# A change to a kernel

A Trainium2 kernel in raw Bass. Each change is traced through the code before it is run; then its result is given, and at the end why.

## The inputs

From the reference program:

~~~python
D_MODEL = 1024
BATCH = 1
SEQ = 128
DEPTH = 2
DEC_BATCH = 1
DEC_SEQ = 512
PAST_LEN = 128
GRID_W = 64
N_MIXERS = 2
N_ATTN_LAYERS = (DEPTH + 1) // 2
N_SSM_LAYERS = DEPTH // 2
N_HEADS = 16
N_KV_HEADS = 4
HEAD_DIM = 64
Q_WIDTH = N_HEADS * HEAD_DIM
KV_WIDTH = N_KV_HEADS * HEAD_DIM
WINDOW = 128
BLOCK = 128
ROPE_BASE = 10000.0
SSM_WIDTH = D_MODEL
SSM_GROUP = 16
N_GROUPS = SSM_WIDTH // SSM_GROUP
STATE = 64
SSM_CHUNK = 128
D_FF = -(-8 * D_MODEL // (3 * 256)) * 256
DN_ALPHA = (2 * DEPTH) ** 0.25
DN_BETA = (8 * DEPTH) ** -0.25
LN_EPS = 1e-5
NEG_INF = -1e30
kernel_name = "hybrid_swa_s5_diffusion_step"
~~~

The reference program's inputs, by name, type and shape:

~~~text
x_prompt: float32 [1, 128, 1024]
x_sample: float32 [1, 512, 1024]
cache_k: float32 [1, 1, 128, 4, 64]
cache_v: float32 [1, 1, 128, 4, 64]
state_ssm_re: float32 [1, 1, 2, 64, 64]
state_ssm_im: float32 [1, 1, 2, 64, 64]
c: float32 [1, 1024]
c_ctx: float32 [1024]
w_ada: float32 [2, 1024, 6144]
b_ada: float32 [2, 6144]
ln_g: float32 [2, 2, 1024]
ln_b: float32 [2, 2, 1024]
w_qkv: float32 [1, 1024, 1536]
w_o: float32 [1, 1024, 1024]
attn_sink: float32 [1, 16]
ssm_w_in: float32 [1, 1024, 1024]
ssm_lam_re: float32 [1, 2, 64, 64]
ssm_lam_im: float32 [1, 2, 64, 64]
ssm_log_dt: float32 [1, 2, 64]
ssm_b_re: float32 [1, 2, 64, 64, 16]
ssm_b_im: float32 [1, 2, 64, 64, 16]
ssm_c_re: float32 [1, 2, 64, 16, 64]
ssm_c_im: float32 [1, 2, 64, 16, 64]
ssm_d: float32 [1, 1024]
ssm_w_glu: float32 [1, 1024, 2048]
ssm_w_out: float32 [1, 1024, 1024]
ffn_w1: float32 [2, 1024, 2816]
ffn_w3: float32 [2, 1024, 2816]
ffn_w2: float32 [2, 2816, 1024]
~~~

## The kernel

This version passes the check below. Parts that the changes do not touch are left out, as marked.

~~~python
from contextlib import ExitStack, nullcontext
import numpy as np
import concourse.bass as bass
from concourse import mybir
ACT = mybir.ActivationFunctionType
ALU = mybir.AluOpType
F32 = mybir.dt.float32
F32R = mybir.dt.float32r
P = 128
D = 1024
KT = D // P
CTX = 128
LAT = 512
TOK = CTX + LAT
HALF = TOK // 2
# ... lines 16 to 18 left out
HD = 64
GROUPS = 64
GCH = 16
STATE = 64
CHUNK = 8
NCHUNK = TOK // CHUNK
CCH = CTX // CHUNK
LCH = LAT // CHUNK
ALPHA = 4.0 ** 0.25
LN_EPS = 1e-5
SCALE = HD ** -0.5
NEG = -1e30
SLOTS = 4
# ... lines 32 to 34 left out
assert sum(_n for _, _n in PHASES) * P == FF
# ... lines 36 to 41 left out
BASE, COUNT = {}, {}
_at = 0
for _name, _n in STAGES:
    BASE[_name], COUNT[_name] = _at, _n
# ... lines 46 to 68 left out
def host_constants():
# ... lines 70 to 81 left out
    for p in range(P):
        axis, half, f = (p % HD) // 32, (p % 32) // 16, p % 16
# ... lines 84 to 88 left out
        self.eng, self.sem, self.n, self.i, self.per = eng, sem, 0, None, 0
# ... lines 90 to 100 left out
def hybrid_step(nc, I, O):
    ctx = ExitStack()
    with ctx:
        def psum(name, shape):
            return ctx.enter_context(nc.psum_tensor(name, shape, F32))
        def sem(name):
            return ctx.enter_context(nc.semaphore(name))
        top = [((nc.sbuf_base + 63) // 64) * 64]
        def place(name, shape, dt=F32, at=None):
            size = int(np.prod(shape[1:])) * 4
            size = (size + 31) // 32 * 32
            where = top[0] if at is None else at
            t = nc.alloc_sbuf_tensor_at(name, shape, dt, offset=where)
            if at is None:
                top[0] += size
            return t, where + size
        def sb(name, shape, dt=F32):
            return place(name, shape, dt)[0]
        X = sb("X", [P, KT, TOK])
# ... lines 120 to 122 left out
        IDENT = sb("IDENT", [P, P])
        MEANW = sb("MEANW", [P, P])
        ONE = sb("ONE", [P, 2])
        PV1 = sb("PV1", [P, P])
        PV2 = sb("PV2", [P, 56])
        MODS = sb("MODS", [P, 2, MODQ, 2])
# ... lines 129 to 134 stand in the diff
        MT = sb("MT", [P, 2, 2, P])
        XH = sb("XH", [P, KT, TOK], F32R)
        xl_at = top[0]
        XL = sb("XL", [P, KT, TOK], F32R)
        AR, AI = sb("AR", [P, 2, GROUPS]), sb("AI", [P, 2, GROUPS])
        H0, FINS = sb("H0", [P, 2, GROUPS]), sb("FINS", [P, 2, GROUPS])
        common_end = top[0]
# ... lines 142 to 144 left out
        HT, ffn_end = place("HT", [P, 2, TOK], at=e)
        ACC, e = place("ACC", [P, TOK], at=ffn_end - 4 * 4 * TOK)
        PIVOT, e = place("PIVOT", [P, TOK], at=e)
        SQA, _e = place("SQA", [P, 3, TOK], at=common_end + 12 * 4 * TOK)
        SQB, _e = place("SQB", [P, 3, TOK], at=xl_at + 4 * 4 * TOK)
        YT, e = place("YT", [P, 2, TOK], at=common_end + 2 * 4 * TOK)
        XM, e = place("XM", [P, 2, TOK], at=e)
        RSTD, e = place("RSTD", [P, TOK], at=e)
        RT, e = place("RT", [P, TOK], at=e)
        STD, ln_end = place("STD", [P, TOK], at=e)
# ... lines 155 to 161 left out
        S, e = place("S", [P, 8, 4 * P], at=e)
        PT, e = place("PT", [P, 4, 4, P], at=e)
        KN, _e = place("KN", [P, 2 * P], at=e - 4 * 2 * P)
# ... lines 165 to 172 left out
        Q1, _e = place("Q1", [P, CHUNK, 4, GCH], at=rows_at)
# ... lines 174 to 176 left out
        CT, e = place("CT", [P, 2, KT, P], at=e)
# ... lines 178 to 206 left out
        UT, _e = place("UT", [P, KT, TOK], at=common_end + 4 * KT * TOK)
# ... lines 208 to 210 left out
        BT, _e = place("BT", [P, 2, 8, 2, P], at=st_end)
# ... lines 212 to 217 left out
        B_SCR = nc.dram_tensor("b_scratch", (ITEMS, P, 8 * P), F32, kind="Internal").ap()
        C_SCR = nc.dram_tensor("c_scratch", (ITEMS, P, 8 * P), F32, kind="Internal").ap()
# ... lines 220 to 226 stand in the diff
        def halves(bank):
            return PS[:, bank:bank + 2, 0:HALF]
        def by_half(ap):
            return ap.rearrange("p (h t) -> p h t", h=2)
# ... lines 231 to 234 left out
        psum_free = sem("psum_free")
        silu_done = sem("silu_done")
        hid_hi = sem("hid_hi")
        hid_lo = sem("hid_lo")
# ... lines 239 to 244 stand in the diff
        attn_in = sem("attn_in")
        memset_done = sem("memset_done")
# ... lines 247 to 258 left out
        x_ready = sem("x_ready")
        xm_ready = sem("xm_ready")
# ... lines 261 to 271 stand in the diff
             "t", "kv", "qrot", "s", "max", "stat", "exp", "p", "tr", "pt", "pv", "oh", "ol")]
        ATTN_DMAS = 5
        (lam_in, ssm_in, ssm_a, ssm_v, ssm_t, bb_ready, g_ready, kern_ps, ks_copied, ks_ready, bp_ready, bt_ps, bt_ready,
# ... lines 275 to 281 left out
        u_out, u_in = [[sem(f"s5_u_{x}{half}") for half in range(2)] for x in ("out", "in")]
# ... lines 283 to 314 left out
        def load_turn(sp, name, i, first=False, after_ada=0):
# ... lines 316 to 328 left out
        def load_ada(sp, first, count, dense=None):
# ... lines 330 to 348 left out
        def split_hi(n, u, ada, first=False):
# ... lines 350 to 353 left out
        def split_lo(n, u):
            nc.vector.wait_ge(hi_ready, n + 1)
            nc.vector.tensor_tensor(WL[:, u], RAW[:, u], WH[:, u].bitcast(F32), ALU.subtract).then_inc(lo_ready, 1)
# ... lines 357 to 369 left out
        norm_after = [BASE["wo"] + 8, BASE["down02"] + 8, BASE["wout"] + 8, BASE["down12"] + 8]
        def pe_stage(pe, name, moving_h, moving_l, kt=KT, ready=None, count=0, paced=False):
            base = BASE[name]
            held = max(kt - 2, 0)
            normed = base + COUNT[name] in norm_after
# ... lines 375 to 381 left out
            def split_panel(n):
                if not isinstance(n, int) or n >= SLOTS:
                    pe.wait_ge(psum_free, n - SLOTS + 1)
                if item_in:
                    item = item_in.pop((n - base) % SLOTS, None)
                    if item is not None:
                        pe.wait_ge(ks_copied, 3 * item + 3)
                        pe.wait_ge(bt_ready, 2 * item + 2)
                pe.wait_ge(hi_ready, n + 1)
                pe.wait_ge(lo_ready, n + 1)
            if paced:
                for u in range(SLOTS):
                    split_panel(base + u)
                for k in range(held):
                    pe.wait_ge(ready, count + k + 1)
# ... lines 397 to 403 stand in the diff
                            pe.wait_ge(ready, count + k + 1)
                        tile(u, k)
                    if u == 0 and (name, 0) in ITEM_AT:
                        pe.wait_ge(psum_free, base)
# ... lines 408 to 414 stand in the diff
                ins.then_inc(pe_done, 1)
            def turn(i):
                for u in range(SLOTS):
                    if normed and u == 2:
                        pe.wait_ge(ln_pivot, norm_after.index(base + 8) + 1)
# ... lines 420 to 426 stand in the diff
                        pe_ssm_start(pe, u)
                    if isinstance(i, int) and u % 2 == 0:
                        pair = 2 * i + u // 2 + 1
                        if pair and (name, pair) in ITEM_AT:
                            pe.wait_ge(psum_free, base + 2 * pair + 2)
# ... lines 432 to 453 left out
        ADA_PARTS = [(0, 0, 2, 3, 0), (0, 2, 6, 7, 0), (1, 0, 2, 7, P), (1, 2, 6, 7, 0)]
# ... lines 455 to 463 left out
        def pool_ada(part):
            g = nc.gpsimd
            layer, first, end, bank, c0 = ADA_PARTS[part]
# ... lines 467 to 475 left out
            for s in range(2):
                for u in range(SLOTS):
                    row = (2 * u + s) * n
# ... lines 479 to 493 left out
        def pe_mods(pe, part):
            layer, first, end, bank, c0 = ADA_PARTS[part]
# ... lines 496 to 508 left out
        def pe_pivot(pe, q):
            pe.wait_ge(ln_sum, 2 * q + 1)
            for h in range(2):
                ins = nc.tensor.matmul(PS[:, 4 + h, 0:HALF], MEANW[:, :], ACC[:, HALF * h:HALF * h + HALF],
                                       start=True, stop=True)
            ins.then_inc(ln_mean, 1)
# ... lines 515 to 530 stand in the diff
        v_link = vchain.link
        def act_gated(name, func):
            base = BASE[name]
            def body(i, last):
                for c in range(2):
                    n = base + SLOTS * i + 2 * c
                    nc.scalar.wait_ge(pe_done, n + 1)
                    nc.scalar.activation(by_half(GT[:, c, :]), halves(4 * c), func).then_inc(silu_done, 1)
# ... lines 539 to 541 left out
                    nc.scalar.wait_ge(psum_free, n + 2)
                    nc.scalar.activation(HH[:, bass.ds(2 * i + c, 1), :].rearrange("p a t -> p (a t)"),
                                         HT[:, c, :], ACT.Copy).then_inc(hid_hi, 1)
# ... lines 545 to 547 left out
        def dve_gated(name, pairs_before):
            base = BASE[name]
# ... lines 550 to 570 left out
        def act_split_only(name):
            base = BASE[name]
# ... lines 573 to 579 left out
        def act_split_norm(name, q):
            a = nc.scalar
            base = BASE[name]
            more = base + COUNT[name] < PANELS
            def split(u):
# ... lines 585 to 591 stand in the diff
                if k >= 3:
                    a.wait_ge(ln_sqsum, 7 * q + k - 2)
                a.activation(squares(q)[:, k % 2 if k else 2, :], X[:, k, :], ACT.Square).then_inc(ln_sq, 1)
            for u in range(SLOTS):
                split_hi(base + u + SLOTS, u, ada=ada_before(name))
            a.wait_ge(memset_done, 3)
# ... lines 598 to 613 stand in the diff
            split(3)
            square(7)
        def stream_parts(permuted):
            if not permuted:
                return [(0, 0, slice(0, CTX), slice(0, CTX)), (1, 0, slice(CTX, HALF), slice(CTX, HALF)),
                        (1, 1, slice(0, HALF), slice(HALF, TOK))]
            return [(s, h, cs, h) for h in range(2) for s, cs in ((0, slice(0, CCH)), (1, slice(CCH, NCHUNK)))]
        def dve_residual(name, layer, gate):
            base = BASE[name]
            v = nc.vector
            def body(i, last):
                for u in range(SLOTS):
# ... lines 626 to 629 left out
                    for s, b, cols, where in stream_parts(layer == 1):
                        if layer == 0:
                            src, dst = PS[:, 2 * u + b, cols], tile[:, where]
                        else:
                            src = PS[:, 2 * u + b, 0:HALF].rearrange("p (t c) -> p t c", c=NCHUNK)[:, :, cols]
                            dst = tile[:, HALF * b:HALF * b + HALF].rearrange("p (t c) -> p t c", c=NCHUNK)[:, :, cols]
# ... lines 636 to 644 left out
        def dve_residual_norm(name, layer, gate, q):
            base = BASE[name]
            v = nc.vector
            more = base + COUNT[name] < PANELS
            def residual(k):
                v.wait_ge(pe_done, base + k + 1)
                col = MODS[:, layer, gate * KT + k, :]
                for s, b, cols, where in stream_parts(layer == 1):
                    if layer == 0:
                        src, dst = PS[:, 2 * (k % SLOTS) + b, cols], X[:, k, where]
                    else:
                        src = PS[:, 2 * (k % SLOTS) + b, 0:HALF].rearrange("p (t c) -> p t c", c=NCHUNK)[:, :, cols]
                        dst = X[:, k, HALF * b:HALF * b + HALF].rearrange("p (t c) -> p t c", c=NCHUNK)[:, :, cols]
                    ins = v.scalar_tensor_tensor(out=dst, in0=src, scalar=col[:, s:s + 1], in1=dst, op0=ALU.mult, op1=ALU.add)
                ins.then_inc(psum_free, 1)
            def add_to_sum(k):
# ... lines 661 to 667 stand in the diff
                v.wait_ge(ln_sqsum, 7 * q + k - 1) if 7 * q + k > 1 else None
                total = squares(q)[:, 2, :]
                v.tensor_tensor(total, total, squares(q)[:, k % 2, :], ALU.add).then_inc(ln_sqsum, 1)
            def split(u):
                if more:
# ... lines 673 to 716 stand in the diff
                for u in range(SLOTS):
                    n = base + SLOTS * i + u
                    nc.vector.wait_ge(pe_done, n + 1)
                    nc.vector.tensor_copy(by_half(dest[:, bass.ds(SLOTS * i + u, 1), :].rearrange("p a t -> p (a t)")),
                                          halves(2 * u)).then_inc(psum_free, 1)
# ... lines 722 to 724 left out
        def dve_mods(part):
            v = nc.vector
            layer, first, end, bank, c0 = ADA_PARTS[part]
# ... lines 728 to 736 left out
            v.tensor_tensor(MODS[:, layer, q], src, bias,
                            ALU.add).then_inc(mods_read, 1)
            v.wait_ge(mods_read, part + 1)
            for sixth in range(first, end):
# ... lines 741 to 743 left out
                if part and sixth % 3 == 1:
# ... lines 745 to 747 left out
                    v_link(v.tensor_tensor(shift, shift, FOLD[:, :, :], ALU.add))
                if sixth % 3 == 2:
                    v_link(v.tensor_scalar(cols, cols, 1.0 / ALPHA, None, ALU.mult))
        def perm_view(tile):
# ... lines 752 to 769 stand in the diff
            v = nc.vector
# ... lines 771 to 793 stand in the diff
            parts = []
            for s in range(2):
                if r == 1:
                    cols = slice(0, CTX) if s == 0 else slice(CTX, TOK)
# ... lines 798 to 803 left out
        def dve_normed(q, r, layer, shift):
            v = nc.vector
            def low(k):
                v.wait_ge(xm_ready, KT * r + k + 1)
                v.wait_ge(xh_ready, KT * r + k + 1)
                v.tensor_tensor(XL[:, k, :], XM[:, k % 2, :], XH[:, k, :].bitcast(F32), ALU.subtract).then_inc(xl_ready, 1)
            def scale(k):
                if k >= 2:
                    dve_norm_center(q, k)
                    v.wait_ge(xh_ready, KT * r + k - 1)
                    v.wait_ge(xm_ready, KT * r + k - 1)
                dve_norm_scale(q, k)
            scale(0)
            for k in range(KT):
                if k >= 2:
                    v.wait_ge(xl_ready, KT * r + k - 1)
                v.wait_ge(ln_y, KT * q + k + 1)
# ... lines 821 to 826 left out
                    low(0)
                if k < KT - 1:
# ... lines 829 to 834 stand in the diff
            for k in range(KT):
                a.wait_ge(ln_y, KT * q + k + 1)
                sc = MODS[:, layer, (shift + 1) * KT + k, :]
                sh = MODS[:, layer, shift * KT + k, :]
# ... lines 839 to 845 stand in the diff
                v.wait_ge(xh_ready, KT * r + k + 1)
                v.tensor_tensor(XL[:, k, :], XM[:, k % 2, :], XH[:, k, :].bitcast(F32), ALU.subtract).then_inc(xl_ready, 1)
            for k in range(KT):
# ... lines 849 to 853 left out
                for s in range(2):
                    cols = slice(0, CTX) if s == 0 else slice(CTX, TOK)
                    src, dst = X[:, k, cols], XM[:, k % 2, cols]
# ... lines 857 to 861 left out
        def act_high(r, k):
            a = nc.scalar
            a.wait_ge(xm_ready, KT * r + k + 1)
            a.activation(XH[:, k, :], XM[:, k % 2, :], ACT.Copy).then_inc(xh_ready, 1)
        def dve_norm_modulate(q, r, layer, shift):
            dve_norm(q)
# ... lines 868 to 875 stand in the diff
        HEADS_OF = [(j, h) for j in range(2) for h in range(2)]
# ... lines 877 to 882 left out
        def pe_attention_start(pe):
            pe.wait_ge(psum_free, qkv_end)
            pe.wait_ge(attn_in, 16 * ATTN_DMAS)
            t = lambda bank, col, src: nc.tensor.transpose(PS[:, bank, P * col:P * col + P], src, IDENT[:, :])
            for bank in range(2):
                for b in range(2):
                    for d in range(2):
                        c0 = CTX + P * (2 * bank + b)
# ... lines 891 to 925 left out
        def queries(block, B):
            first = 0 if block is None else block * P + CTX
# ... lines 928 to 1038 left out
        def pe_attention(pe):
            pe.wait_ge(att_kv, 5)
            pe_scores(pe, 0)
            for t, (block, B, pair) in enumerate(STEPS):
# ... lines 1043 to 1058 left out
                for k in range(kt):
                    val = VN[:, 0, :] if block is None else CV[:, :] if k == 0 else VN[:, first_key(block) + k, :]
                    for h in range(2):
                        c0 = P * B + HD * h
# ... lines 1063 to 1068 left out
        def complex_mult(eng, chn, out_re, out_im, ar, ai, br, bi, t1, t2, minus_bi=None):
# ... lines 1070 to 1075 left out
        def pool_ssm_start(g):
# ... lines 1077 to 1084 left out
            for r, nm in enumerate(("re", "im")):
                for d in range(2):
                    rows = slice(STATE * d, STATE * d + STATE)
# ... lines 1088 to 1098 left out
        def act_discretise():
            a = nc.scalar
            a.wait_ge(lam_in, 16 * LAM_DMAS)
            a.activation(LDT[:, :], LDT[:, :], ACT.Exp).then_inc(ssm_a, 1)
            a.wait_ge(ssm_v, 1)
            a.activation(MAG[:, :], ZR[:, :], ACT.Exp).then_inc(ssm_a, 1)
            a.wait_ge(ssm_v, 2)
            a.activation(SINH[:, :], ZI[:, :], ACT.Sin, scale=0.5).then_inc(ssm_a, 1)
            a.activation(SIN[:, :], ZI[:, :], ACT.Sin).then_inc(ssm_a, 1)
        def act_ssm_start(piece):
            a = nc.scalar
            if piece == 0:
                a.wait_ge(ssm_t, 1)
                a.activation(AC[:, :, :], PS[:, 0, 0:6 * GROUPS].rearrange("p (a g) -> p a g", g=GROUPS), ACT.Copy).then_inc(ssm_a, 1)
                return
# ... lines 1114 to 1120 stand in the diff
            a.activation(POWX[0:64, :, 1:10, :], POW[0:64], ACT.Copy).then_inc(ssm_a, 1)
            a.activation(POWX[0:64, :, 0, :], POW[0:64, :, 0, :], ACT.Copy).then_inc(ssm_a, 1)
            a.activation(POWX[64:P, :, 0:9, :], POW[64:P][:, :, ::-1, :], ACT.Copy).then_inc(ssm_a, 1)
            a.activation(POWX[64:P, :, 9, :], POW[64:P, :, 0, :], ACT.Copy).then_inc(ssm_a, 1)
        def dve_discretise():
# ... lines 1126 to 1129 left out
            v.wait_ge(ssm_a, 1)
# ... lines 1131 to 1187 left out
        def pool_inputs(g):
# ... lines 1189 to 1196 left out
            g.tensor_tensor(BB[:, 1], BB[:, 1], BW1[:, :, :], ALU.add).then_inc(bb_ready, 1)
            g.wait_ge(bb_ready, 1)
            g.wait_ge(ssm_a, 13)
            g.wait_ge(ssm_v, 5)
        def pe_ssm_start(pe, u):
            if u == 1:
                pe.wait_ge(psum_free, BASE["wo"] + 5)
                pe.wait_ge(ssm_v, 3)
                for r in range(6):
                    ins = nc.tensor.transpose(PS[:, 0, GROUPS * r:GROUPS * r + GROUPS], GM[:, r].rearrange("g d p -> g (d p)"),
# ... lines 1207 to 1217 stand in the diff
            T, slot, half = b // 2, b % 2, slice(64 * (b % 2), 64 * (b % 2) + 64)
            c = [CT[:, r, T, half].rearrange("p (g n) -> p g n", n=GCH).unsqueeze(1).to_broadcast([P, 10, 4, GCH]) for r in range(2)]
            pw = [POWX[:, r, :, 4 * b:4 * b + 4].unsqueeze(3).to_broadcast([P, 10, 4, GCH]) for r in range(2)]
            out = [G[:, slot, r].rearrange("p g k n -> p k g n") for r in range(2)]
            part = W1[:, :, :, :].rearrange("p g k n -> p k g n")
            if b == 0:
                v.wait_ge(bb_ready, 1)
                v.wait_ge(ssm_a, 13)
# ... lines 1226 to 1445 left out
        def dve_ssm():
# ... lines 1447 to 1456 left out
            def run(trips, first, n, count0):
                with loop(v, trips) as i:
                    for u in range(UN):
                        c = count0 + 4 * UN * i + 4 * u
                        s = first + UN * i + u
                        if n == 2:
                            last = both[:, :, bass.ds(s - 1, 1), :].rearrange("p a s (r g) -> p (a s) r g", r=2)
                            now = both[:, :, bass.ds(s, 1), :].rearrange("p a s (r g) -> p (a s) r g", r=2)
                        else:
                            last, now = ST[:, bass.ds(s - 1, 1)], ST[:, bass.ds(s, 1)]
# ... lines 1467 to 1471 left out
                        v.tensor_tensor(t2[:, :, ::-1, :], last, ai, ALU.mult).then_inc(scan_t, 1)
                        v.wait_ge(scan_t, c + 1)
                        v.tensor_tensor(now, now, t1, ALU.add).then_inc(scan_t, 1)
                        v.wait_ge(scan_t, c + 3)
                        v.tensor_tensor(now, now, t2, ALU.add).then_inc(scan_t, 1)
# ... lines 1477 to 1481 left out
            v.tensor_copy(FINS[:, :, :], ST[:, CCH, :, :]).then_inc(scan_done, 1)
# ... lines 1483 to 1485 left out
            for m in range(KT):
                v.wait_ge(gelu_hi, m + 1)
# ... lines 1488 to 1516 stand in the diff
            rows = [(0, 0, I["b_ada"].rearrange("l (q p) -> (l q) p", p=P)),
                    (0, 96, I["ln_g"].rearrange("l i (k p) -> (l i k) p", p=P)),
                    (1, 0, I["ln_b"].rearrange("l i (k p) -> (l i k) p", p=P)),
                    (1, 32, I["c_ctx"].rearrange("(k p) -> k p", p=P)),
# ... lines 1521 to 1524 left out
            sp.dma_start(IDENT[:, :], I["k_ident"]).then_inc(const_in, 16)
# ... lines 1526 to 1533 left out
            for name, _n in STAGES[2:]:
                if name == "glu":
                    load_turn(sp, name, 0)
                    load_ada(sp, ADA_SECOND, ADA - ADA_SECOND, dense=ADA_THIRD_AT)
                    load_outputs_matrices(sp)
                    for i in range(1, COUNT[name] // SLOTS):
# ... lines 1540 to 1552 stand in the diff
            for b in range(5):
                src = I["x_prompt"][0] if b == 0 else I["x_sample"][0][P * (b - 1):P * b, :]
                a.dma_start(XN[:, b, :], src).then_inc(x_in, 16)
            a.dma_start(MASK[:, :], I["k_masks"]).then_inc(attn_in, 16)
            a.dma_start(ROPE[:, 0, :], I["k_rope"][0]).then_inc(attn_in, 16)
            a.dma_start(ROPE[:, 1, :], I["k_rope"][1]).then_inc(attn_in, 16)
            a.dma_start(CK[:, :], I["cache_k"][0, 0].rearrange("s h d -> s (h d)")).then_inc(attn_in, 16)
            a.dma_start(CV[:, :], I["cache_v"][0, 0].rearrange("s h d -> s (h d)")).then_inc(attn_in, 16)
            a.dma_start(SINK[:, :], I["attn_sink"][0:1, :].to_broadcast([P, HEADS])).then_inc(sink_in, 16)
            a.wait_ge(sv_t, 1)
            a.activation(PV1[:, :], PS[:, 0, 0:P], ACT.Copy).then_inc(pv_ready, 1)
            a.activation(PV2[:, :], PS[:, 1, 0:56], ACT.Copy).then_inc(pv_ready, 1)
# ... lines 1565 to 1596 left out
                if ph < 2:
                    act_split_only(f"down1{ph}")
# ... lines 1599 to 1607 stand in the diff
            nc.vector.memset(ONE[:, :], 1.0).then_inc(memset_done, 1)
            nc.vector.memset(SC[:, :, :], 0.0).then_inc(memset_done, 1)
            v.wait_ge(const_in, 16)
            v.tensor_reduce(SUMS[:, :], IDENT[:, :].rearrange("p (u s) -> p s u", u=SLOTS)[:, 0:GCH, :],
                            mybir.AxisListType.X, ALU.add).then_inc(sums_ready, 1)
# ... lines 1613 to 1646 left out
                if ph < 2:
                    dve_residual(f"down1{ph}", 1, 5)
# ... lines 1649 to 1658 stand in the diff
            g.wait_ge(att_kv, 4)
            g.dma_start(O["new_k"][0, 0].rearrange("s h d -> s (h d)"), KN[:, :]).then_inc(kv_out, 16)
            g.dma_start(O["new_v"][0, 0].rearrange("s h d -> s (h d)"), VN[:, 0, :]).then_inc(kv_out, 16)
# ... lines 1662 to 1664 left out
            pool_inputs(g)
            for b in range(ITEMS):
# ... lines 1667 to 1672 stand in the diff
            pe.wait_ge(const_in, 16)
            nc.tensor.transpose(PS[:, 0, 0:P], SV[:, 0, :], IDENT[:, :])
            nc.tensor.transpose(PS[:, 1, 0:56], SV[0:56, 1, :], IDENT[0:56, 0:56]).then_inc(sv_t, 1)
# ... lines 1676 to 1697 left out
            pe.wait_ge(ssm_a, 9)
            pe_ffn(pe, 0, 1)
            pe_norm(pe, 1)
            pe_stage(pe, "win", XH, XL, ready=xl_ready, count=2 * KT, paced=True)
            pe_ssm(pe)
            pe_stage(pe, "glu", XH, XL, ready=gelu_lo, paced=True)
# ... lines 1704 to 1711 stand in the diff
    import concourse.bacc as bacc
    from concourse.bass_utils import run_bass_kernel_spmd
# ... lines 1714 to 1722 left out
~~~

## The check

Each version is built for the chip and then run in the instruction-level simulator with its race detector on. The run must end, and the outputs must be finite and agree with the reference within bounds. A version can fail by a data race, a semaphore race, a deadlock, NaN or inf, wrong values, a read of memory that it has not written, or a refusal by the build. The simulator fills memory that was never written with NaN and refuses most reads of bytes that still belong to an earlier tile.

## Change 1, to the kernel above

~~~diff
--- before.py
+++ after.py
@@ -129,6 +129,7 @@
         SC = sb("SC", [P, KT, QUAD])
         SUMS = sb("SUMS", [P, GCH])
         FOLD = sb("FOLD", [P, KT, 2])
+        NS = sb("NS", [P, 6, 5])
         rows_at = top[0]
         ROWS = sb("ROWS", [P, SLOTS * P])
         mt_at = top[0]
@@ -220,7 +221,9 @@
         M_SCR = nc.dram_tensor("m_scratch", (2, 2, SLOTS, MODQ * P), F32, kind="Internal").ap()
         K_SCR = nc.dram_tensor("k_scratch", (GROUPS, 2 * GCH, 15 * GCH), F32, kind="Internal").ap()
         U_SCR = nc.dram_tensor("u_scratch", (D, TOK), F32, kind="Internal").ap()
-        OUTN, _e = place("OUTN", [P, 2, D], at=common_end)
+        GAIN, e = place("GAIN", [P, D], at=ffn_end)
+        OFFSET, e = place("OFFSET", [P, D], at=e)
+        OUTN, e = place("OUTN", [P, 5, D], at=e)
         assert e <= nc.sbuf_usable_end, (e, nc.sbuf_usable_end)
         PS = psum("PS", [P, 8, 512])
         PSF = PS[:, :, :].rearrange("p b n -> p (b n)")
@@ -239,6 +242,7 @@
         dve_chain = sem("dve_chain")
         pool_chain = sem("pool_chain")
         sink_in = sem("sink_in")
+        gains_in = sem("gains_in")
         small_in = sem("small_in")
         const_in = sem("const_in")
         x_in = sem("x_in")
@@ -261,11 +265,12 @@
         xh_ready = sem("xh_ready")
         xl_ready = sem("xl_ready")
         ln_sum, ln_mean, ln_cent = sem("ln_sum"), sem("ln_mean"), sem("ln_cent")
-        ln_pivot, ln_msq, ln_m, ln_off, ln_var = sem("ln_pivot"), sem("ln_msq"), sem("ln_m"), sem("ln_off"), sem("ln_var")
+        ln_pivot, ln_s, ln_rs, ln_wide = sem("ln_pivot"), sem("ln_s"), sem("ln_rs"), sem("ln_wide")
+        ln_m, ln_off, ln_var = sem("ln_m"), sem("ln_off"), sem("ln_var")
         ln_sq, ln_sqsum, ln_ms, ln_std = sem("ln_sq"), sem("ln_sqsum"), sem("ln_ms"), sem("ln_std")
         ln_y, ln_x = sem("ln_y"), sem("ln_x")
         out_t, out_a, out_v = sem("out_t"), sem("out_a"), sem("out_v")
-        out_dma = [sem(f"out_dma{u}") for u in range(2)]
+        out_dma = sem("out_dma")
         kv_out = sem("kv_out")
         (att_t, att_kv, att_qrot, att_s, att_max, att_stat, att_exp, att_p, att_tr, att_pt,
          att_pv, att_oh, att_ol) = [sem("att_" + x) for x in (
@@ -397,7 +402,7 @@
                     for u in range(SLOTS):
                         tile(u, k)
             else:
-                for u in range(SLOTS):
+                for u in range(2):
                     split_panel(base + u)
                     for k in range(held):
                         if u == 0:
@@ -408,7 +413,10 @@
                         pe_item(pe, ITEM_AT[name, 0], 4)
                         item_in[2] = item_in[3] = ITEM_AT[name, 0]
             for u in range(SLOTS):
-                for k in range(held, kt):
+                whole = u >= 2 and not paced
+                if whole:
+                    split_panel(base + u)
+                for k in range(0 if whole else held, kt):
                     if u == 0:
                         pe.wait_ge(ready, count + k + 1)
                     ins = tile(u, k)
@@ -420,7 +428,7 @@
                     split_panel(base + SLOTS * (i + 1) + u)
                     for k in range(kt):
                         ins = tile(u, k)
-                        if normed and u == 1 and k == 1:
+                        if normed and u == 0 and k == kt // 2:
                             pe_pivot(pe, norm_after.index(base + 8))
                     ins.then_inc(pe_done, 1)
                     if isinstance(i, int) and name == "wo" and u < 3:
@@ -515,16 +523,24 @@
         def pe_norm(pe, q):
             if q == 0:
                 pe.wait_ge(ssm_a, 7)
+            bank = 0 if q < 3 else 6
             pe.wait_ge(ln_sum, 2 * q + 2)
-            for h in range(2):
-                ins = nc.tensor.matmul(PS[:, h, 0:HALF], MEANW[:, :], ACC[:, HALF * h:HALF * h + HALF],
-                                       start=True, stop=True)
+            for b in range(5):
+                ins = nc.tensor.matmul(PS[:, bank, b:b + 1], ACC[:, P * b:P * b + P], MEANW[:, 0:1], start=True, stop=True)
             ins.then_inc(ln_mean, 1)
             pe.wait_ge(ln_sqsum, 7 * q + 7)
-            for h in range(2):
-                ins = nc.tensor.matmul(PS[:, 2 + h, 0:HALF], MEANW[:, :], squares(q)[:, 2, HALF * h:HALF * h + HALF],
-                                       start=True, stop=True)
+            for b in range(5):
+                ins = nc.tensor.matmul(PS[:, bank + 1, b:b + 1], squares(q)[:, 2, P * b:P * b + P], MEANW[:, 0:1], start=True, stop=True)
             ins.then_inc(ln_ms, 1)
+            if q == 3:
+                return
+            for row, at, ready in ((0, 1024, ln_s), (3, 2048, ln_rs)):
+                pe.wait_ge(ready, q + 1)
+                for b in range(5):
+                    ins = nc.tensor.matmul(PSF[:, at + P * b:at + P * b + P], NS[:, row, b:b + 1].to_broadcast([P, P]), IDENT[:, :],
+                                           start=True, stop=True)
+                ins.then_inc(ln_wide, 1)
+            pe.wait_ge(ln_m, 2 * q + 2)
         def squares(q):
             return SQB if q else SQA
         vchain = Chain(nc.vector, dve_chain)
@@ -585,7 +601,7 @@
                 if more:
                     split_hi(base + SLOTS + u + SLOTS, u, ada=ada_before(name))
             def square(k):
-                if k < 5:
+                if k < 4:
                     a.wait_ge(ln_cent, KT * q + k + 1)
                 else:
                     a.wait_ge(psum_free, base + k + 1)
@@ -598,16 +614,16 @@
             a.activation(ONE[:, 1:2], ONE[:, 0:1], ACT.Sqrt)
             if q == 0:
                 a.wait_ge(kv_out, 32)
-            split(0)
             for k in range(3):
                 square(k)
+            split(0)
+            square(3)
+            square(4)
             split(1)
-            for k in range(3, 5):
-                square(k)
-            split(2)
             square(5)
             if q == 0:
                 act_ssm_start(0)
+            split(2)
             square(6)
             if q == 0:
                 act_ssm_start(1)
@@ -661,7 +677,7 @@
                 v.wait_ge(psum_free, base + k + 1)
                 return v.tensor_tensor(ACC[:, :], ACC[:, :], X[:, k, :], ALU.add)
             def center(k):
-                v.wait_ge(psum_free, base + min(k, 4) + 1)
+                v.wait_ge(psum_free, base + min(k, 3) + 1)
                 v.tensor_tensor(X[:, k, :], X[:, k, :], PIVOT[:, :], ALU.subtract).then_inc(ln_cent, 1)
             def add_square(k):
                 v.wait_ge(ln_sq, KT * q + k + 1)
@@ -673,44 +689,45 @@
                     split_lo(base + SLOTS + u + SLOTS, u)
             for k in range(SLOTS):
                 residual(k)
-                if k == 1:
+                if k == 0:
                     v.wait_ge(psum_free, base + 1)
                     v_link(v.tensor_copy(ACC[:, :], X[:, 0, :]))
-                if k > 1:
-                    v_link(add_to_sum(k - 1))
-                if k == 3:
-                    add_to_sum(3).then_inc(ln_sum, 1)
+                elif k < 3:
+                    v_link(add_to_sum(k))
+                else:
+                    add_to_sum(k).then_inc(ln_sum, 1)
                 split_lo(base + k + SLOTS, k)
-            residual(4)
-            split(0)
             v.wait_ge(ln_mean, 2 * q + 1)
             v.tensor_scalar(by_half(PIVOT[:, :]), halves(4), 2.0, None, ALU.mult).then_inc(ln_pivot, 1)
             v.wait_ge(ln_pivot, q + 1)
+            for k in range(5):
+                center(k)
             v_link(v.scalar_tensor_tensor(out=ACC[:, :], in0=PIVOT[:, :], scalar=-4.0, in1=ACC[:, :], op0=ALU.mult, op1=ALU.add))
-            for k in range(6):
-                center(k)
+            v.wait_ge(ln_cent, KT * q + 5)
+            residual(4)
+            v_link(add_to_sum(4))
+            split(0)
+            center(5)
+            add_square(1)
+            add_square(2)
             v.wait_ge(ln_cent, KT * q + 6)
             residual(5)
-            v_link(add_to_sum(4))
             v_link(add_to_sum(5))
             split(1)
             center(6)
-            add_square(1)
-            add_square(2)
+            add_square(3)
+            add_square(4)
             v.wait_ge(ln_cent, KT * q + 7)
             residual(6)
             v_link(add_to_sum(6))
-            split(2)
             center(7)
-            add_square(3)
-            add_square(4)
             add_square(5)
+            add_square(6)
             v.wait_ge(ln_cent, KT * q + 8)
             residual(7)
             add_to_sum(7).then_inc(ln_sum, 1)
-            add_square(6)
             add_square(7)
-            split(3)
+            split(2)
         def dve_store(name, dest):
             base = BASE[name]
             def body(i, last):
@@ -752,18 +769,25 @@
             return tile.rearrange("p (t c) -> p t c", c=NCHUNK)
         def dve_norm(q):
             v = nc.vector
+            bank = 0 if q < 3 else 6
+            s = lambda i: NS[:, i, :]
+            v.wait_ge(ln_mean, 2 * q + 2)
+            v.tensor_copy(s(0), PS[:, bank, 0:5]).then_inc(ln_s, 1)
+            v.wait_ge(ln_s, q + 1)
+            v_link(v.tensor_tensor(s(1), s(0), s(0), ALU.mult))
             v.wait_ge(ln_ms, q + 1)
-            v.wait_ge(ln_msq, q + 1)
-            v.scalar_tensor_tensor(out=by_half(RT[:, :]), in0=halves(2), scalar=LN_EPS / ALPHA ** 2,
-                                   in1=by_half(STD[:, :]), op0=ALU.add, op1=ALU.subtract).then_inc(ln_var, 1)
-            v.wait_ge(ln_m, q + 1)
-            for k in range(2):
-                dve_norm_center(q, k)
+            v.scalar_tensor_tensor(out=s(2), in0=PS[:, bank + 1, 0:5], scalar=LN_EPS / ALPHA ** 2, in1=s(1),
+                                   op0=ALU.add, op1=ALU.subtract).then_inc(ln_var, 1)
+            if q < 3:
+                v.wait_ge(ln_m, 2 * q + 1)
+                dve_norm_center(q, 0)
             v.wait_ge(ln_std, q + 1)
-            v_link(v.reciprocal(RSTD[:, :], STD[:, :]))
-            v_link(v.tensor_tensor(RT[:, :], RT[:, :], RSTD[:, :], ALU.mult))
-            v_link(v.tensor_tensor(RT[:, :], RT[:, :], RSTD[:, :], ALU.mult))
-            v_link(v.scalar_tensor_tensor(out=RSTD[:, :], in0=RT[:, :], scalar=3.0, in1=RSTD[:, :], op0=ALU.subtract, op1=ALU.mult))
+            v_link(v.reciprocal(s(3), s(4)))
+            v_link(v.tensor_tensor(s(5), s(2), s(3), ALU.mult))
+            v_link(v.tensor_tensor(s(5), s(5), s(3), ALU.mult))
+            v.scalar_tensor_tensor(out=s(3), in0=s(5), scalar=3.0, in1=s(3), op0=ALU.subtract, op1=ALU.mult).then_inc(ln_rs, 1)
+            if q < 3:
+                dve_norm_center(q, 1)
         def dve_norm_center(q, k):
             nc.vector.tensor_tensor(X[:, k, :], X[:, k, :], ACC[:, :], ALU.subtract).then_inc(ln_off, 1)
         def dve_norm_scale(q, k):
@@ -771,23 +795,26 @@
             if k >= 2:
                 v.wait_ge(ln_x, KT * q + k - 1)
             v.wait_ge(ln_off, KT * q + k + 1)
+            if k == 0:
+                v.wait_ge(ln_wide, 2 * q + 2)
+            else:
+                v.wait_ge(ln_m, 2 * q + 2)
             v.scalar_tensor_tensor(out=YT[:, k % 2, :], in0=X[:, k, :], scalar=PV1[:, 2 * MODQ + KT * q + k:2 * MODQ + KT * q + k + 1],
-                                   in1=RSTD[:, :], op0=ALU.mult, op1=ALU.mult).then_inc(ln_y, 1)
+                                   in1=RSTD[:, :] if k else PSF[:, 2048:2048 + TOK], op0=ALU.mult, op1=ALU.mult).then_inc(ln_y, 1)
         def act_norm(q):
             a = nc.scalar
-            a.wait_ge(ln_mean, 2 * q + 2)
-            a.activation(by_half(STD[:, :]), halves(0), ACT.Square).then_inc(ln_msq, 1)
-            a.activation(by_half(ACC[:, :]), halves(0), ACT.Copy).then_inc(ln_m, 1)
             a.wait_ge(ln_var, q + 1)
-            a.activation(STD[:, :], RT[:, :], ACT.Sqrt).then_inc(ln_std, 1)
+            a.activation(NS[:, 4, :], NS[:, 2, :], ACT.Sqrt).then_inc(ln_std, 1)
+            if q == 3:
+                return
+            a.wait_ge(ln_wide, 2 * q + 1)
+            a.activation(ACC[:, :], PSF[:, 1024:1024 + TOK], ACT.Copy).then_inc(ln_m, 1)
         def act_norm_shift(q, k):
             a = nc.scalar
             a.wait_ge(ln_y, KT * q + k + 1)
             src, dst = YT[:, k % 2, :], X[:, k, :]
             if q == 1:
                 src, dst = src.rearrange("p (c t) -> p t c", t=CHUNK), perm_view(dst)
-            if q == 3:
-                src, dst = perm_view(src), dst.rearrange("p (c t) -> p t c", t=CHUNK)
             a.activation(dst, src, ACT.Identity, bias=PV2[:, KT * q + k:KT * q + k + 1]).then_inc(ln_x, 1)
         def sections(r, k, dest):
             y = YT[:, k % 2, :]
@@ -829,6 +856,8 @@
                     scale(k + 1)
                 if k:
                     low(k)
+                if k == 0:
+                    split_lo(norm_after[q] + 3, 3)
             v.wait_ge(ln_x, KT * q + KT)
         def act_normed(q, r, layer, shift):
             a = nc.scalar
@@ -839,7 +868,11 @@
                 for s, (src, dst) in enumerate(sections(r, k, XH[:, k, :])):
                     ins = a.activation(dst, src, ACT.Identity, bias=sh[:, s:s + 1], scale=sc[:, s:s + 1])
                 ins.then_inc(xh_ready, 1)
+                if k == 0:
+                    a.activation(RSTD[:, :], PSF[:, 2048:2048 + TOK], ACT.Copy).then_inc(ln_m, 1)
                 act_norm_shift(q, k)
+                if q == 0 and k == 0:
+                    act_ssm_start(2)
         def dve_modulate(r, layer, shift, before):
             v = nc.vector
             def low(k):
@@ -868,8 +901,6 @@
             dve_normed(q, r, layer, shift)
         def act_norm_modulate(q, r, layer, shift):
             act_norm(q)
-            if q == 0:
-                act_ssm_start(2)
             act_normed(q, r, layer, shift)
         qkv_end = BASE["wo"]
         STEPS = [(block, B, pair) for block in (None, 0, 1, 2, 3) for B in range(2) for pair in range(2)]
@@ -1114,7 +1145,7 @@
             for n in range(2 * piece - 2, 2 * piece):
                 a.wait_ge(ssm_t, 2 + n)
                 a.activation(CT[:, n // 2, 4 * (n % 2):4 * (n % 2) + 4, :].rearrange("p a n -> p (a n)"),
-                             PS[:, 2 + n, :], ACT.Copy).then_inc(ssm_a, 1)
+                             PS[:, 2 + n if piece == 1 else 4 + n, :], ACT.Copy).then_inc(ssm_a, 1)
         def act_powers():
             a = nc.scalar
             a.wait_ge(ssm_v, 4)
@@ -1207,11 +1238,12 @@
                                               IDENT[0:GROUPS, 0:GROUPS])
                 ins.then_inc(ssm_t, 1)
             if u >= 2:
-                pe.wait_ge(psum_free, BASE["wo"] + 4 + u)
+                pe.wait_ge(psum_free, BASE["wo"] + (8 if u == 3 else 4 + u))
+                first = 6 if u == 3 else 2
                 pe.wait_ge(ssm_in, 16 * SSM_DMAS)
                 for n in range(2):
                     for T in range(4):
-                        ins = nc.tensor.transpose(PS[:, 2 * u - 2 + n, P * T:P * T + P], CT[:, u - 2, 4 * n + T, :], IDENT[:, :])
+                        ins = nc.tensor.transpose(PS[:, first + n, P * T:P * T + P], CT[:, u - 2, 4 * n + T, :], IDENT[:, :])
                     ins.then_inc(ssm_t, 1)
         def dve_kernels(b):
             v = nc.vector
@@ -1488,29 +1520,54 @@
                 v.tensor_tensor(XL[:, m, :], YIN[:, m, :], XH[:, m, :].bitcast(F32), ALU.subtract).then_inc(gelu_lo, 1)
         def XBANK(k):
             return 4 + 2 * (k % 2)
-        def act_out(a):
+        def dve_out(v):
+            v.wait_ge(ln_rs, 4)
+            v.wait_ge(gains_in, 32)
+            v_link(v.tensor_scalar(NS[:, 3, :], NS[:, 3, :], -0.5, None, ALU.mult))
             for b in range(5):
-                a.wait_ge(out_t, 2 * b + 1)
-                if b >= 2:
-                    a.wait_ge(out_dma[b % 2], 16 * (b // 2))
-                a.activation(OUTN[:, b % 2, 0:512], PS[:, 2 * (b % 4), :], ACT.Copy).then_inc(out_a, 1)
-        def dve_out(v):
+                v.wait_ge(out_t, b + 1)
+                at = 1024 * (b % 4)
+                v.scalar_tensor_tensor(out=OUTN[:, b, :], in0=PSF[:, at:at + D], scalar=NS[:, 0, b:b + 1], in1=GAIN[:, :],
+                                       op0=ALU.subtract, op1=ALU.mult).then_inc(out_a, 1)
+                v.wait_ge(out_a, b + 1)
+                v.scalar_tensor_tensor(out=OUTN[:, b, :], in0=OUTN[:, b, :], scalar=NS[:, 3, b:b + 1], in1=OFFSET[:, :],
+                                       op0=ALU.mult, op1=ALU.add).then_inc(out_v, 1)
+        def out_pieces(b):
+            pieces, i = [], P * b
+            while i < P * b + P:
+                t, c = divmod(i, NCHUNK)
+                stop = min(P * b + P, i - c + (CCH if c < CCH else NCHUNK))
+                dst, c0 = (O["y_prompt"], c) if c < CCH else (O["y_sample"], c - CCH)
+                pieces.append((slice(i - P * b, stop - P * b),
+                               dst[0].rearrange("(c t) n -> t c n", t=CHUNK)[t, c0:c0 + stop - i, :]))
+                i = stop
+            return pieces
+        def store_tokens(eng, half):
             for b in range(5):
-                v.wait_ge(out_t, 2 * b + 2)
-                if b >= 2:
-                    v.wait_ge(out_dma[b % 2], 16 * (b // 2))
-                nc.vector.tensor_copy(OUTN[:, b % 2, 512:1024], PS[:, 2 * (b % 4) + 1, :]).then_inc(out_v, 1)
-        def pe_out(pe, q):
-            pe.wait_ge(ln_x, KT * q + KT)
-            for b in range(5):
-                if b >= 4:
-                    pe.wait_ge(out_a, b - 3)
-                    pe.wait_ge(out_v, b - 3)
-                for k in range(KT):
-                    ins = nc.tensor.transpose(PS[:, 2 * (b % 4) + k // 4, P * (k % 4):P * (k % 4) + P],
-                                              X[:, k, P * b:P * b + P], IDENT[:, :])
-                    if k % 4 == 3:
-                        ins.then_inc(out_t, 1)
+                eng.wait_ge(out_v, b + 1)
+                for rows, dst in out_pieces(b)[half::2]:
+                    eng.dma_start(dst, OUTN[rows, b, :]).then_inc(out_dma, 16)
+        def pe_out(pe):
+            def turn_tokens(k, b):
+                return nc.tensor.transpose(PS[:, 2 * (b % 4) + k // 4, P * (k % 4):P * (k % 4) + P],
+                                           X[:, k, P * b:P * b + P], IDENT[:, :])
+            pe.wait_ge(psum_free, norm_after[3] - 1)
+            pe.wait_ge(ln_cent, 4 * KT)
+            for k in range(KT - 1):
+                for b in range(3):
+                    turn_tokens(k, b)
+            pe.wait_ge(psum_free, norm_after[3])
+            for b in range(3):
+                turn_tokens(KT - 1, b).then_inc(out_t, 1)
+            pe_norm(pe, 3)
+            pe.wait_ge(ln_var, 4)
+            for k in range(KT):
+                ins = turn_tokens(k, 3)
+            ins.then_inc(out_t, 1)
+            pe.wait_ge(out_a, 1)
+            for k in range(KT):
+                ins = turn_tokens(k, 4)
+            ins.then_inc(out_t, 1)
         block = ctx.enter_context(nc.Block())
         @block.sync
         def _(sp):
@@ -1540,13 +1597,8 @@
                         load_turn(sp, name, i, after_ada=ADA if i == 1 else 0)
                 else:
                     load_stage(sp, name)
-            for b in range(5):
-                sp.wait_ge(out_a, b + 1)
-                sp.wait_ge(out_v, b + 1)
-                dst = O["y_prompt"][0] if b == 0 else O["y_sample"][0][P * (b - 1):P * b, :]
-                sp.dma_start(dst, OUTN[:, b % 2, :]).then_inc(out_dma[b % 2], 16)
-            sp.wait_ge(out_dma[0], 48)
-            sp.wait_ge(out_dma[1], 32)
+            store_tokens(sp, 0)
+            sp.wait_ge(out_dma, 16 * sum(len(out_pieces(b)) for b in range(5)))
             sp.wait_ge(kv_out, 32)
         @block.scalar
         def _(a):
@@ -1599,9 +1651,7 @@
             act_split_norm("down12", 3)
             last = 3
             act_norm(last)
-            for k in range(KT):
-                act_norm_shift(last, k)
-            act_out(a)
+            store_tokens(a, 1)
         @block.vector
         def _(v):
             nc.vector.memset(MEANW[:, :], 1.0 / D).then_inc(memset_done, 1)
@@ -1649,10 +1699,6 @@
             dve_residual_norm("down12", 1, 5, 3)
             last = 3
             dve_norm(last)
-            for k in range(KT):
-                if k >= 2:
-                    dve_norm_center(last, k)
-                dve_norm_scale(last, k)
             dve_out(v)
         @block.gpsimd
         def _(g):
@@ -1667,6 +1713,9 @@
                 pool_powers(g, b)
             pool_ssm(g)
             g.wait_ge(fin_out, 32)
+            g.wait_ge(psum_free, BASE["wout"] + 8)
+            g.dma_start(GAIN[:, :], I["ln_g"].rearrange("l i n -> (l i) n")[3:4, :].to_broadcast([P, D])).then_inc(gains_in, 16)
+            g.dma_start(OFFSET[:, :], I["ln_b"].rearrange("l i n -> (l i) n")[3:4, :].to_broadcast([P, D])).then_inc(gains_in, 16)
         @block.tensor
         def _(pe):
             pe.wait_ge(small_in, 96)
@@ -1704,8 +1753,7 @@
             pe_stage(pe, "wout", HH, HL, ready=hid_lo, count=PAIRS_BEFORE["glu"])
             pe_norm(pe, 2)
             pe_ffn(pe, 1, 3)
-            pe_norm(pe, 3)
-            pe_out(pe, 3)
+            pe_out(pe)
 OUTPUTS = {"y_prompt": (1, CTX, D), "y_sample": (1, LAT, D), "new_k": (1, 1, CTX, KV_HEADS, HD),
            "new_v": (1, 1, CTX, KV_HEADS, HD), "new_re": (1, 1, 2, GROUPS, STATE), "new_im": (1, 1, 2, GROUPS, STATE)}
 def kernel(**inputs):
~~~

### Trace

1. The hunks, in order:
   - New `NS [P,6,5]` (120 bytes, padded to 128).
   - `GAIN`, `OFFSET` and a five-block `OUTN` placed from `ffn_end`.
   - Semaphores `gains_in`, `ln_s`, `ln_rs`, `ln_wide`; `ln_msq` dropped; a single `out_dma`.
   - `pe_stage` runs `u>=2` whole; the pivot moves to `u == 0`, `k == kt // 2`.
   - `pe_norm` makes token-major statistics in banks 0/1 (6/7 for q=3), then broadcasts in banks 2-5.
   - ACT and DVE split, square and centre order changes.
   - `dve_norm`, scaling and `act_norm` use `NS` and `PSF`.
   - `split_lo(norm_after[q] + 3, 3)` moves into `dve_normed`.
   - `act_ssm_start(2)` moves, and its banks become 6/7.
   - The output path is rewritten: `dve_out`, `out_pieces`, `store_tokens`, `pe_out`, and Pool loads of the gains.

2. Space. `GAIN`+`OFFSET`+`OUTN` is 4096+4096+20480 = 28672 bytes after `ffn_end`. The total cannot be formed because the weight and hidden placements are left out; the assert now covers this `e`. `GAIN` lies past `GT`/`HT`, so layer-1 FFN tiles below `ffn_end` do not meet it. The Pool load waits `psum_free >= BASE["wout"] + 8`, after the S5 panels have been consumed. S5 buffers in left-out lines cannot be checked further.

3. Could the whole-panel order in `pe_stage` deadlock? Panels 0 and 1 do held tiles and then finish; 2 and 3 call `split_panel` then run k=0..kt-1. Item 0 still runs under `u == 0` in the first loop and sets `item_in[2]`, `item_in[3]`, so the pops for panels 2 and 3 still find it. PE now blocks later than before, and each panel is split once. Paced stages keep their own four splits. Closed.

4. Pivot. `pe_pivot` waits `ln_sum, 2q+1` and writes banks 4/5 during panel base+4 (banks 0/1). That increment is on `add_to_sum(3)`, after residual 2 emptied banks 4/5. Panel 6 rewrites them only after `ln_pivot`. Splits for base+4..7 all come in the first DVE and ACT loops, so PE reaches the pivot. Closed.

5. DVE against ACT in the norm tail.
   - DVE: centres 0-4, residual 4, split 0, centre 5, adds 1,2, residual 5, split 1, centre 6, adds 3,4, residual 6, centre 7, adds 5,6, residual 7, add 7, split 2.
   - ACT: squares 0-2, split 0, squares 3,4, split 1, square 5, split 2, square 6, split 3, square 7.
   - Split 0 needs panel 4, which needs only the pivot. Square 3 needs `ln_sqsum` 7q+1 (add 1, issued before residual 5). Square 4 needs residual 4 and add 2. DVE split 1 thus meets ACT split 1.
   - Add 6 needs square 6, after ACT split 2: panel 6 and residual 6, both earlier. Square 7 needs residual 7 and add 5. No cycle.
   - Does square 4 read an uncentred X? Centre 4 precedes residual 4 by `v.wait_ge(ln_cent, KT * q + 5)`, and the square waits for the residual. Closed.
   - The sum: ACC holds blocks 0-3 less four pivots, then centred 4-7. Correct.

6. Moved low split. Its number is base+8+3, as `split(3)` gave. `dve_normed` reaches it after `scale(1)`, which needs `ln_m` 2q+2 from ACT, not the next PE stage. Paced `win` waits for it without feeding it. `hi_ready` comes from ACT split 3, before `act_norm`. q=3 has no following stage. Closed.

7. Statistics, q=0: `ln_mean` reaches 2, DVE copies bank 0 to row 0, `ln_s`=1. PE writes bank 1 meanwhile, a different bank. `s(2)` has one PSUM input, satisfying the limit stated by the Trainium skill's "PSUM — Partial Sum Buffer". ACT takes the root and PE broadcasts row 0 into PSF 1024:1664 (banks 2/3, with 128-column pieces ending at 1536, so none crosses a bank).
   - ACT copies ACC (`ln_m`=1); DVE centres block 0, makes row 3, `ln_rs`=1; PE writes banks 4/5, `ln_wide`=2.
   - DVE scale 0 waits 2 and reads banks 4/5. ACT's RSTD copy follows its wait on `ln_y`, so those two reads do not collide. `ln_m`=2 releases PE and scale 1.
   - q=1 gives 3/4, q=2 gives 5/6. Rows 0 and 3 are rewritten only after DVE has passed `ln_wide` 2q+2. Closed.

8. Operands. `NS[:, row, b:b+1].to_broadcast([P, P])` as stationary against IDENT gives out[m,n]=NS[n], the required row broadcast. The later dimension has step 0, while partitions stay in dim 0. The mean matmul has [P,128] stationary and [P,1] moving, giving tokens on partitions. Each output stays inside a bank; `start=True` clearing neighbours' bits does no harm, as nothing accumulates.

9. SSM transposes. u=3 waits wo+8 and writes banks 6/7; ACT piece 2 reads `4 + n` = 6,7. Piece 1 reads 2,3. Counts: discretise 4, piece 0 gives 5, piece 1 gives 7, piece 2 gives 9. `pe_norm` waits 7 before banks 0-5; `pe.wait_ge(ssm_a, 9)` precedes panel use of 6/7. ACT reaches piece 2 after scale 0, which PE has already fed. The call for u=3 and possible `pe_mods` between are left out; the printed order closes.

10. Last norm. `pe_out` waits base+7 and `ln_cent` 32, so X blocks 0-6 are final and banks 0-5 free; DVE may still read 6/7 in residual 7. Block 7 then waits base+8. Statistics take 6/7, and token block 3 takes them after `ln_var` 4, which follows both DVE reads. Token block 4 waits `out_a` 1 before reusing banks 0/1. `out_t` is 1..5. PE returns for q=3 before any `ln_m` wait, and DVE skips its own. Closed.

11. Values. Row 3 is (v·r²-3)·r, about -2 over the deviation; `dve_out` multiplies it by -0.5. Row `[3:4]` of the gain and bias is layer 1, norm 1. (X-mean)·gain·r+offset is layer norm. In-place OUTN waits `out_a`.

12. Stores. X index i = 80t+c is token 8c+t, split at c=16. Block 0 gives rows 0:16 (prompt t=0), 16:80 (sample t=0), 80:96 (prompt t=1), 96:128 (sample, c0=0, 32 rows). The middle boundary 256 falls on 240+16 and adds no split; 128, 384, 512 do. Block 4 ends at 640. Total 16+3 = 19 pieces, 304 increments. SP and ACT take alternate pieces, and the only wait is for the full 304, so completion order across queues cannot satisfy it early. "DMA: Bandwidth & Descriptors" warns about intermediate values; none is used. `gains_in` likewise is waited only at its full 32.

13. Weighing: no fault is found in printed lines. Riskiest is the double reading of banks 4/5 by DVE scale 0 and the ACT RSTD copy before PE reuses them; `a.wait_ge(ln_y, KT * q + k + 1)` and `pe.wait_ge(ln_m, 2 * q + 2)` close it. Residual risk lies in left-out placements and calls. The forecast is a pass.

Verdict before the run: it passes the check (chance of passing: 81 in 100).

### Result

The version passed the check. It also gave the right result on a Trainium2 chip.

## Why change 1 passed

A near version failed with a data race:

~~~text
PsumBankConflict: PSUM bank conflict (core 0): Activation READ(PS) and the earlier DVE READ(PS) both use PSUM bank 2, partitions 0-31, and nothing orders them: the earlier instruction is DVE instruction #555 and engine Activation is only synchronized with DVE instructions through #554.
Prior Instruction I-3928 : DVE TensorTensor wait:S[ln_wide]>=1 out=[dt.float32@X_49_set:[[5120, 128], [1, 640]]] in=[dt.float32@X_49_set:[[5120, 128], [1, 640]], dt.float32@PS_set+1024:[[4096, 128], [1, 640]]] op=AluOpType.subtract  update:S[ln_off]++1
[cut]
~~~

From that version to this one:

~~~diff
--- before.py
+++ after.py
@@ -780,6 +780,6 @@
                                    op0=ALU.add, op1=ALU.subtract).then_inc(ln_var, 1)
             if q < 3:
-                v.wait_ge(ln_wide, 2 * q + 1)
-                dve_norm_center(q, 0, PSF[:, 1024:1024 + TOK])
+                v.wait_ge(ln_m, 2 * q + 1)
+                dve_norm_center(q, 0)
             v.wait_ge(ln_std, q + 1)
             v_link(v.reciprocal(s(3), s(4)))
@@ -788,7 +788,7 @@
             v.scalar_tensor_tensor(out=s(3), in0=s(5), scalar=3.0, in1=s(3), op0=ALU.subtract, op1=ALU.mult).then_inc(ln_rs, 1)
             if q < 3:
-                dve_norm_center(q, 1, PSF[:, 1024:1024 + TOK])
-        def dve_norm_center(q, k, mean):
-            nc.vector.tensor_tensor(X[:, k, :], X[:, k, :], mean, ALU.subtract).then_inc(ln_off, 1)
+                dve_norm_center(q, 1)
+        def dve_norm_center(q, k):
+            nc.vector.tensor_tensor(X[:, k, :], X[:, k, :], ACC[:, :], ALU.subtract).then_inc(ln_off, 1)
         def dve_norm_scale(q, k):
             v = nc.vector
@@ -810,6 +810,4 @@
             a.wait_ge(ln_wide, 2 * q + 1)
             a.activation(ACC[:, :], PSF[:, 1024:1024 + TOK], ACT.Copy).then_inc(ln_m, 1)
-            a.wait_ge(ln_wide, 2 * q + 2)
-            a.activation(RSTD[:, :], PSF[:, 2048:2048 + TOK], ACT.Copy).then_inc(ln_m, 1)
         def act_norm_shift(q, k):
             a = nc.scalar
@@ -839,6 +837,5 @@
             def scale(k):
                 if k >= 2:
-                    v.wait_ge(ln_m, 2 * q + 1)
-                    dve_norm_center(q, k, ACC[:, :])
+                    dve_norm_center(q, k)
                     v.wait_ge(xh_ready, KT * r + k - 1)
                     v.wait_ge(xm_ready, KT * r + k - 1)
@@ -872,4 +869,6 @@
                     ins = a.activation(dst, src, ACT.Identity, bias=sh[:, s:s + 1], scale=sc[:, s:s + 1])
                 ins.then_inc(xh_ready, 1)
+                if k == 0:
+                    a.activation(RSTD[:, :], PSF[:, 2048:2048 + TOK], ACT.Copy).then_inc(ln_m, 1)
                 act_norm_shift(q, k)
                 if q == 0 and k == 0:
~~~

The easiest place to break is the broadcast mean in banks 2/3. PE writes it to PSF 1024:1664, and ACT copies it out: `a.activation(ACC[:, :], PSF[:, 1024:1024 + TOK], ACT.Copy).then_inc(ln_m, 1)`.

In the near version DVE also read those banks. Its `dve_norm_center(q, 0, PSF[:, 1024:1024 + TOK])` waited only `ln_wide, 2 * q + 1`, the same value ACT's copy waits for. Nothing ordered the two reads. The message names the DVE TensorTensor with `wait:S[ln_wide]>=1`, reading `PS_set+1024` in bank 2. The ACT reader is likely the ACC copy; its instruction is not printed.

The passing version waits `v.wait_ge(ln_m, 2 * q + 1)`, which the copy itself increments, and centres from `ACC[:, :]`. ACT is then the only reader of the broadcast mean in banks 2/3.

The deciding rule is in the message, and the Trainium skill's "PSUM — Partial Sum Buffer" agrees: two engines in one bank and quadrant collide, reads against reads included.

Banks 4/5 do have two readers. DVE's scale 0 reads them and increments `ln_y`; ACT's RSTD copy is queued behind `a.wait_ge(ln_y, KT * q + k + 1)`. PE reuses banks only after `pe.wait_ge(ln_m, 2 * q + 2)`.

The trace in hindsight. The forecast was right. Step 7 decided it: it traced the ACC copy raising `ln_m` to 1 before DVE centres block 0, and put the RSTD copy behind `ln_y`. It did not quote `v.wait_ge(ln_m, 2 * q + 1)` or name a clash in banks 2/3; step 13 ranked banks 4/5 as riskiest instead, while the near run failed in bank 2.

Recounted: 19 pieces and 304 increments, 28672 bytes, `ssm_a` 4, 5, 7, 9.

Steps 2 and 9 rested partly on left-out lines, the placements and the u=3 call. The pass settles those doubts for the simulated run, and the chip run gave the right result.

To carry over. When a change makes a PSUM result feed both ACT and DVE from one bank and quadrant, check that one engine's read is ordered behind the other's, as by a wait on a semaphore raised by the other's read; a shared wait on the producer leaves the two reads unordered.
